# A change to a kernel

A Trainium2 kernel in Tile. Each change is traced through the code before it is run; then its result is given, and at the end why.

## The inputs

From the reference program:

~~~python
D_MODEL = 1024
BATCH = 1
SEQ = 1024
DEPTH = 1
N_MIXERS = 4
NORM_EPS = 1e-6
GLA_HEADS = 4
GLA_DK = D_MODEL // 2
GLA_DV = D_MODEL
GLA_RANK = 16
GLA_TAU = 16.0
GLA_CHUNK = 64
GLA_IN = 2 * GLA_DK + 2 * GLA_DV + GLA_RANK
RWKV_HEAD = 64
RWKV_HEADS = D_MODEL // RWKV_HEAD
RWKV_DECAY_RANK = 64
RWKV_A_RANK = 64
RWKV_GATE_RANK = 128
RWKV_GN_EPS = 64e-5
RWKV_SHIFT_MIXES = 6
SB_HEADS = 16
SB_HEAD_DIM = D_MODEL // SB_HEADS
SB_BLOCK = 128
ML_HEADS = 4
ML_DK = D_MODEL // 2
ML_DV = D_MODEL
ML_CHUNK = 64
ML_IN = 2 * ML_DK + 2 * ML_DV + 2 * ML_HEADS
FFN_DIM = 2816
CONV_WIDTH = 3
kernel_name = "hybrid_gla_rwkv7_stickbreak_mlstm_trunk"
~~~

The reference program's inputs, by name, type and shape:

~~~text
x: float32 [1, 1024, 1024]
l0_norm1: float32 [1024]
l0_gla_w_in: float32 [1024, 3088]
l0_gla_w_alpha_up: float32 [16, 512]
l0_gla_b_alpha: float32 [512]
l0_gla_out_norm: float32 [1024]
l0_gla_w_out: float32 [1024, 1024]
l0_norm2: float32 [1024]
l0_ffn_w_up: float32 [1024, 5632]
l0_ffn_conv_w: float32 [3, 5632]
l0_ffn_conv_b: float32 [5632]
l0_ffn_w_down: float32 [2816, 1024]
l1_norm1: float32 [1024]
l1_rwkv_mu: float32 [6, 1024]
l1_rwkv_w_rkv: float32 [3, 1024, 1024]
l1_rwkv_w0: float32 [1024]
l1_rwkv_w1: float32 [1024, 64]
l1_rwkv_w2: float32 [64, 1024]
l1_rwkv_a0: float32 [1024]
l1_rwkv_a1: float32 [1024, 64]
l1_rwkv_a2: float32 [64, 1024]
l1_rwkv_g1: float32 [1024, 128]
l1_rwkv_g2: float32 [128, 1024]
l1_rwkv_k_k: float32 [1024]
l1_rwkv_k_a: float32 [1024]
l1_rwkv_r_k: float32 [1024]
l1_rwkv_gn_g: float32 [1024]
l1_rwkv_gn_b: float32 [1024]
l1_rwkv_w_out: float32 [1024, 1024]
l1_norm2: float32 [1024]
l1_ffn_w_up: float32 [1024, 5632]
l1_ffn_conv_w: float32 [3, 5632]
l1_ffn_conv_b: float32 [5632]
l1_ffn_w_down: float32 [2816, 1024]
l2_norm1: float32 [1024]
l2_sb_w_qkv: float32 [1024, 3072]
l2_sb_w_out: float32 [1024, 1024]
l2_norm2: float32 [1024]
l2_ffn_w_up: float32 [1024, 5632]
l2_ffn_conv_w: float32 [3, 5632]
l2_ffn_conv_b: float32 [5632]
l2_ffn_w_down: float32 [2816, 1024]
l3_norm1: float32 [1024]
l3_ml_w_in: float32 [1024, 3080]
l3_ml_b_if: float32 [8]
l3_ml_out_norm: float32 [1024]
l3_ml_w_out: float32 [1024, 1024]
l3_norm2: float32 [1024]
l3_ffn_w_up: float32 [1024, 5632]
l3_ffn_conv_w: float32 [3, 5632]
l3_ffn_conv_b: float32 [5632]
l3_ffn_w_down: float32 [2816, 1024]
final_norm: float32 [1024]
~~~

## The kernel

This version passes the check below. Parts that the changes do not touch are left out, as marked.

~~~python
from contextlib import ExitStack, nullcontext
import concourse.bass as bass
import concourse.tile as tile
from concourse import mybir
from concourse._compat import with_exitstack
F32 = mybir.dt.float32
F32R = mybir.dt.float32r
I32 = mybir.dt.int32
AF = mybir.ActivationFunctionType
ALU = mybir.AluOpType
PSUM = bass.MemoryType.PSUM
P = 128
S = 1024
D = 1024
KT = D // P
H = 4
DK = 128
DV = 256
RANK = 16
VA = 256 + 2 * RANK
TAU = 16.0
FF = 2816
NF = FF // P
EPS = 1e-6
NG = S // P
N_WARM = 8
RAW = 4
Y_POOL = (1, 3, 5)
Y_DVE = (6,)
SQ_HP = 5
Q1_A = 2
Q1_B = 3
HALF = 512
U_QK = 0
U_V = U_QK + 2 * H
U_R = U_V + 2 * H
U_O = U_R + 8
U_F = U_O + 8
N_UNITS = U_F + 3 * NF
POOL_SPLIT = {U_F, U_F + 1, U_F + 2, U_F + 3, U_F + 4, U_F + 5}
V_N1 = 0
V_BA = V_N1 + KT
V_CW = V_BA + H
V_CB = V_CW + 6 * NF
N_VEC = V_CB + 2 * NF
@with_exitstack
def gla_convffn_kernel(
    ctx: ExitStack,
    tc: tile.TileContext,
    xT: bass.AP,
# ... lines 51 to 54 left out
    vec: bass.AP,
    bcs: bass.AP,
    cst: bass.AP,
    out: bass.AP,
):
    nc = tc.nc
    const = ctx.enter_context(tc.tile_pool(name="const", bufs=1))
    big = ctx.enter_context(tc.tile_pool(name="big", bufs=1))
    wp = ctx.enter_context(tc.tile_pool(name="wp", bufs=1))
    dram = ctx.enter_context(tc.tile_pool(name="dram", bufs=1, space=bass.MemoryType.DRAM))
    T = big.tile([P, 12, 4, HALF], F32R, name="T")
    def load_unit(i):
        raw = wp.tile([P, 1024], F32, name="raw", tag="raw", bufs=RAW)
        nc.sync.dma_start(out=raw, in_=w[i])
        return raw
    def split_unit(raw, eng):
        hi = wp.tile([P, 1024], F32R, name="whi", tag="whi", bufs=5)
        lo = wp.tile([P, 1024], F32R, name="wlo", tag="wlo", bufs=5)
        nc.scalar.copy(out=hi, in_=raw)
        eng.tensor_tensor(out=lo, in0=raw, in1=hi.bitcast(F32), op=ALU.subtract)
        return hi, lo
    def unit(i):
        return split_unit(load_unit(i), nc.gpsimd if i in POOL_SPLIT else nc.vector)
    def mm3(outs, ah, al, bh, bl, start, stop):
        n = len(outs)
        for j in range(n):
            nc.tensor.matmul(out=outs[j], lhsT=ah, rhs=bh[j], start=start, stop=False)
        for j in range(n):
            nc.tensor.matmul(out=outs[j], lhsT=ah, rhs=bl[j], start=False, stop=False)
        for j in range(n):
            nc.tensor.matmul(out=outs[j], lhsT=al, rhs=bh[j], start=False, stop=stop)
    def hid(half, kt, hl):
        return half * 4 + (kt // 4) * 2 + hl
    n1_sb = const.tile([P, KT], F32, name="n1_sb")
    vec_sb = const.tile([P, N_VEC], F32, name="vec_sb")
    ident = const.tile([P, P], F32, name="ident")
    mask = const.tile([P, P], F32, name="mask")
    ones = const.tile([P, P], F32, name="ones")
    mhalf = const.tile([P, 8], F32, name="mhalf")
    nc.gpsimd.memset(ones, 1.0)
    nc.gpsimd.memset(mhalf, -0.5)
    ones_r = const.tile([P, P], F32R, name="ones_r")
    warm = const.tile([P, 1], F32, name="warm")
    nc.scalar.activation(out=warm, in_=ones[:, 0:1], func=AF.Exp)
    nc.scalar.copy(out=ones_r, in_=ones)
    ss_o = const.tile([P, H * NG], F32, name="ss_o")
    rstd_o = const.tile([P, H * NG], F32, name="rstd_o")
    ss_2 = const.tile([P, NG], F32, name="ss_2")
    rstd_2 = const.tile([P, NG], F32, name="rstd_2")
    rstd_1 = const.tile([P, NG], F32, name="rstd_1")
    def rsqrt(dst, ss, n):
        k = ss.shape[-1]
        nc.gpsimd.tensor_scalar(out=dst, in0=ss, scalar1=1.0 / n, scalar2=EPS, op0=ALU.mult, op1=ALU.add)
        nc.gpsimd.tensor_tensor(out=dst, in0=dst, in1=mhalf[:, 0:k], op=ALU.pow)
    o_dram = dram.tile([P, NG, D], F32, name="o_dram")
    gla_stack = ExitStack()
    ps_stack = ExitStack()
    pa_stack = ExitStack()
    pa = [ctx.enter_context(tc.tile_pool(name="pa0", bufs=1, space=PSUM)),
          pa_stack.enter_context(tc.tile_pool(name="pa1", bufs=1, space=PSUM, side="right"))]
    sm = ps_stack.enter_context(tc.tile_pool(name="sm", bufs=4, space=PSUM))
    gb = gla_stack.enter_context(tc.tile_pool(name="gb", bufs=1))
    early = ExitStack()
    def mm_psum(i, shape, name):
        return pa[i].tile(shape, F32, name=name, tag=f"mm{i}")
    g1 = early.enter_context(tc.tile_pool(name="g1", bufs=1, side="right"))
    rstd_bc = g1.tile([P, S], F32, name="rstd_bc")
    ast = g1.tile([P, S], F32R, name="ast")
    ust = g1.tile([P, 4 * P], F32R, name="ust")
    sqsum = g1.tile([P, S], F32, name="sqsum", tag="tmp1")
    def tmp2():
        return g1.tile([P, S], F32, name="tmp2", tag="tmp2")
    w_ps = sm.tile([P, P], F32, name="w_ps", tag="sm")
    for _ in range(N_WARM):
        nc.tensor.matmul(out=w_ps, lhsT=ones, rhs=ones, start=True, stop=True)
    q_ps = mm_psum(0, [P, S], "q_ps")
    k_ps = mm_psum(1, [P, S], "k_ps")
    for kt in range(KT):
        i_hi, i_lo = hid(0, kt, 0), hid(0, kt, 1)
        gain = n1_sb[:, kt:kt + 1]
        if kt == 0:
            raw = g1.tile([P, S], F32, name="raw0", tag="q_f")
            nc.sync.dma_start(out=raw[:, 0:HALF], in_=xT[kt, :, 0:HALF])
            nc.sync.dma_start(out=n1_sb, in_=vec[:, V_N1:V_N1 + KT])
            wr = [wp.tile([P, 1024], F32, name="raw", tag="raw", bufs=RAW) for _ in range(2)]
            wh = [wp.tile([P, 1024], F32R, name="whi", tag="whi", bufs=5) for _ in range(2)]
            wl = [wp.tile([P, 1024], F32R, name="wlo", tag="wlo", bufs=5) for _ in range(2)]
# ... lines 142 to 145 left out
        else:
            if kt == 2:
                raw = g1.tile([P, S], F32, name="raw2", tag="k_f")
            else:
                raw = wp.tile([P, S], F32, name="raw", tag="raw", bufs=RAW)
# ... lines 151 to 172 left out
        with tc.high_priority() if kt >= SQ_HP else nullcontext():
            if kt == 0:
                nc.scalar.activation(out=sqsum, in_=raw, func=AF.Square)
            else:
                sq = g1.tile([P, S], F32, name="sq", tag="tmp2" if kt % 2 else "q_f")
# ... lines 178 to 180 left out
        for ps, whi, wlo in ((q_ps, wh[0], wl[0]), (k_ps, wh[1], wl[1])):
# ... lines 182 to 188 left out
    war = g1.tile([P, KT, RANK], F32, name="war")
# ... lines 190 to 193 left out
    nc.scalar.copy(out=wva[:, :, DV:DV + RANK], in_=war)
    nc.vector.tensor_tensor(out=wva[:, :, DV + RANK:VA], in0=war, in1=wva[:, :, DV:DV + RANK].bitcast(F32),
                            op=ALU.subtract)
    for j in range(2):
        raw = load_unit(U_V + j).rearrange("p (k c) -> p k c", c=DV)
        hi = wva[:, 4 * j:4 * j + 4, 0:DV]
        lo = wp.tile([P, 4, DV], F32R, name="wlo", tag="wlo", bufs=5)
        nc.scalar.copy(out=hi, in_=raw)
# ... lines 202 to 205 left out
    def evac_qk(q_ps, k_ps):
        q_f = g1.tile([P, S], F32, name="q_f")
        k_f = g1.tile([P, S], F32, name="k_f")
        nc.vector.scalar_tensor_tensor(out=q_f, in0=q_ps, scalar=DK ** -0.5, in1=rstd_bc,
                                       op0=ALU.mult, op1=ALU.mult)
        nc.vector.tensor_tensor(out=k_f, in0=k_ps, in1=rstd_bc, op=ALU.mult)
        return q_f, k_f
    vhi = T[:, 8, :, :].rearrange("p a (b c) -> p (a b) c", c=DV)
    vlo = T[:, 9, :, :].rearrange("p a (b c) -> p (a b) c", c=DV)
    a32 = g1.tile([P, NG, 2 * RANK], F32, name="a32")
    def v_evac(tok, v_ps):
        rs = rstd_1[:, tok:tok + 1]
        nc.scalar.activation(out=vhi[:, tok, :], in_=v_ps, func=AF.Copy, scale=rs)
        nc.vector.scalar_tensor_tensor(out=vlo[:, tok, :], in0=v_ps, scalar=rs,
                                       in1=vhi[:, tok, :].bitcast(F32), op0=ALU.mult, op1=ALU.subtract)
    def va_mm(tok):
        ps = sm.tile([P, HALF], F32, name="va_ps", tag="sm")
        cs = slice((tok % 4) * P, (tok % 4) * P + P)
        for kt in range(KT):
            xh, xl = (T[:, hid(tok // 4, kt, i), kt % 4, cs] for i in range(2))
            nc.tensor.matmul(out=ps[:, 0:VA], lhsT=xh, rhs=wva[:, kt, :], start=kt == 0, stop=False)
            nc.tensor.matmul(out=ps[:, 0:DV], lhsT=xh, rhs=wvl[kt // 4][:, kt % 4, :], start=False, stop=False)
            nc.tensor.matmul(out=ps[:, 0:DV + RANK], lhsT=xl, rhs=wva[:, kt, 0:DV + RANK], start=False,
                             stop=kt == KT - 1)
        return ps
    def va_evac(tok, ps):
        v_evac(tok, ps[:, 0:DV])
        nc.scalar.activation(out=a32[:, tok, :], in_=ps[:, DV:VA], func=AF.Copy, scale=rstd_1[:, tok:tok + 1])
    ss_1 = const.tile([P, NG], F32, name="ss_1")
    ET = mybir.EngineType
    with tc.manual_schedule(engines={ET.PE, ET.Activation, ET.DVE}):
        st_ps = sm.tile([P, NG], F32, name="st_ps", tag="sm")
# ... lines 238 to 240 left out
        nc.scalar.copy(out=ss_1, in_=st_ps)
        rsqrt(rstd_1, ss_1, D)
        va_ps = [va_mm(tok) for tok in range(3)]
        rhl = [const.tile([P, NG], F32R, name=f"rhl{i}") for i in range(2)]
        nc.vector.tensor_copy(out=rhl[0], in_=rstd_1)
        nc.vector.tensor_tensor(out=rhl[1], in0=rstd_1, in1=rhl[0].bitcast(F32), op=ALU.subtract)
        diag = [g1.tile([P, S], F32R, name=f"diag{i}", tag=f"tmp{i + 1}") for i in range(2)]
# ... lines 248 to 252 left out
        for n in range(2):
            b_ps = sm.tile([P, HALF], F32, name="b_ps", tag="sm")
# ... lines 255 to 262 left out
    for tok in (2, 3):
        va_evac(tok, va_ps[tok])
    for tok in range(4, NG):
        va_evac(tok, va_mm(tok))
    uraw = g1.tile([P, 4 * P], F32, name="uraw", tag="tmp2")
    nc.sync.dma_start(out=uraw, in_=wau)
    nc.scalar.copy(out=ust, in_=uraw)
    nc.vector.tensor_tensor(out=ust[32:64, :], in0=uraw[32:64, :], in1=ust[32:64, :].bitcast(F32),
                            op=ALU.subtract)
    arep = g1.tile([P, NG, P], F32, name="arep", tag="tmp1")
    nc.gpsimd.memset(arep, 0.0)
    nc.vector.tensor_tensor(out=arep.rearrange("p g (r c) -> p g r c", c=32)[:, :, 0:3, 0:RANK],
                            in0=a32[:, :, 0:RANK].unsqueeze(2).broadcast_to([P, NG, 3, RANK]),
                            in1=a32[:, :, RANK:].unsqueeze(2).broadcast_to([P, NG, 3, RANK]), op=ALU.add)
    def qk_mm(ps, ww, kts):
        for kt in kts:
            ks = slice(kt * P, kt * P + P)
            mm3([ps[:, 0:HALF], ps[:, HALF:S]], ww[0][:, ks], ww[1][:, ks],
                [T[:, hid(n, kt, 0), kt % 4, :] for n in range(2)],
                [T[:, hid(n, kt, 1), kt % 4, :] for n in range(2)],
                kt == 0, kt == KT - 1)
    def z_mm(h, n):
        z_ps = sm.tile([P, HALF], F32, name="z_ps", tag="sm")
        z_i = nc.tensor.matmul(out=z_ps, lhsT=ust[:, h * P:(h + 1) * P], rhs=ast[:, n * HALF:(n + 1) * HALF],
                               start=True, stop=True)
        return z_ps, z_i
    w_q1 = unit(U_QK + 2)
    ps_q1 = mm_psum(0, [P, S], "qk_ps")
    with tc.manual_schedule(engines={ET.PE}):
        qk_mm(ps_q1, w_q1, range(0, Q1_A))
        for n in range(2):
            at_ps = sm.tile([P, 4, P], F32, name="at_ps", tag="sm")
# ... lines 295 to 302 left out
    for i in range(2):
        t = gb.tile([P, P], F32, name=f"sc_f{i}")
        nc.gpsimd.memset(t, 0.0)
        sc_f.append(t)
    kT = gb.tile([P, 2, NG, P], F32R, name="kT")
    sc_n = 0
    for h in range(H):
# ... lines 310 to 322 left out
        t1 = g1.tile([P, S], F32, name="t1", tag="tmp1")
# ... lines 324 to 338 left out
        cg = gb.tile([P, NG], F32, name="cg", bufs=2)
# ... lines 340 to 352 left out
        for f, hi, lo in ((q_f, qhi, qlo), (k_f, khi, klo)):
            nc.scalar.copy(out=hi, in_=f)
            nc.vector.tensor_tensor(out=lo, in0=f, in1=hi.bitcast(F32), op=ALU.subtract)
        for q4 in range(2):
            kt_ps = sm.tile([P, 4, P], F32, name="kt_ps", tag="sm")
# ... lines 358 to 379 left out
        def scores(g):
            nonlocal sc_n
            gs = slice(g * P, (g + 1) * P)
            s_ps = sm.tile([P, P], F32, name="s_ps", tag="sm")
# ... lines 384 to 387 left out
            sch = gb.tile([P, P], F32R, name="sch", bufs=2)
            scl = gb.tile([P, P], F32R, name="scl", bufs=2)
# ... lines 390 to 392 left out
        def state(g, U):
            u_ps = sm.tile([P, DV], F32, name="u_ps", tag="sm")
            mm3([u_ps], kT[:, 0, g, :], kT[:, 1, g, :], [vhi[:, g, :]], [vlo[:, g, :]], True, True)
            Un = gb.tile([P, DV], F32, name="U", tag="U", bufs=2)
# ... lines 397 to 402 left out
            shi = gb.tile([P, DV], F32R, name="shi", bufs=2)
            slo = gb.tile([P, DV], F32R, name="slo", bufs=2)
# ... lines 405 to 409 left out
        st = (None, None, None)
        o_sb = None
        for g in range(NG):
            gs = slice(g * P, (g + 1) * P)
            stn = state(g, st[0]) if g < NG - 1 else None
            scn = scores(g + 1) if g < NG - 1 else None
            o_ps = sm.tile([P, DV], F32, name="o_ps", tag="sm")
            mm3([o_ps], sc[0], sc[1], [vhi[:, g, :]], [vlo[:, g, :]], True, g == 0)
            if g > 0:
                mm3([o_ps], qhi[:, gs], qlo[:, gs], [st[1]], [st[2]], False, True)
            if g % 2 == 0:
                o_sb = gb.tile([P, 2, DV], F32, name="o_sb", bufs=2)
            nc.vector.tensor_copy(out=o_sb[:, g % 2, :], in_=o_ps)
            junk = gb.tile([P, DV], F32, name="junk")
            nc.scalar.activation(out=junk, in_=o_ps, func=AF.Square,
                                 accum_out=ss_o[:, h * NG + g:h * NG + g + 1])
            if g % 2 == 1:
                nc.gpsimd.dma_start(out=o_dram[:, g - 1:g + 1, h * DV:(h + 1) * DV], in_=o_sb)
            sc, st = scn, stn
        rsqrt(rstd_o[:, h * NG:(h + 1) * NG], ss_o[:, h * NG:(h + 1) * NG], DV)
    pa_stack.close()
    rst = ExitStack()
    pr = rst.enter_context(tc.tile_pool(name="pr", bufs=2, space=PSUM, side="right"))
    rp = rst.enter_context(tc.tile_pool(name="rp", bufs=2, side="right"))
    onb = rp.tile([P, D], F32, name="nbc", tag="nbc", bufs=1)
    nc.gpsimd.dma_start(out=onb, in_=bcs[0])
    gla_stack.close()
    x2p = ctx.enter_context(tc.tile_pool(name="x2p", bufs=1))
    x2 = x2p.tile([P, NG, D], F32, name="x2")
    def gidx(c, half):
        return (8 + 2 * half) if c == 0 else 2 * half
    for c in range(2):
        wr = [unit(U_R + 4 * c + j) for j in range(4)]
        for tok in range(NG):
            ps = pr.tile([P, HALF], F32, name="r_ps", tag="r")
            half, cs = tok // 4, slice((tok % 4) * P, (tok % 4) * P + P)
            for kt in range(KT):
                whi, wlo = wr[kt // 2]
                wc = slice((kt % 2) * HALF, (kt % 2 + 1) * HALF)
                mm3([ps], T[:, hid(half, kt, 0), kt % 4, cs], T[:, hid(half, kt, 1), kt % 4, cs],
                    [whi[:, wc]], [wlo[:, wc]], kt == 0, kt == KT - 1)
            og = rp.tile([P, HALF], F32, name="og", bufs=3)
            nc.gpsimd.dma_start(out=og, in_=o_dram[:, tok, c * HALF:(c + 1) * HALF])
            nc.gpsimd.tensor_tensor(out=og, in0=og, in1=onb[:, c * HALF:(c + 1) * HALF], op=ALU.mult)
            sr = rp.tile([P, HALF], F32, name="sr", tag="h2")
            nc.scalar.activation(out=sr, in_=ps, func=AF.Silu, scale=rstd_1[:, tok:tok + 1])
            for hh in range(2):
                col = (2 * c + hh) * NG + tok
                hs = slice(hh * DV, (hh + 1) * DV)
                nc.vector.scalar_tensor_tensor(out=og[:, hs], in0=og[:, hs], scalar=rstd_o[:, col:col + 1],
                                               in1=sr[:, hs], op0=ALU.mult, op1=ALU.mult)
            gt_ps = sm.tile([P, 4, P], F32, name="gt_ps", tag="sm")
            for vt in range(4):
                nc.tensor.transpose(out=gt_ps[:, vt, :], in_=og[:, vt * P:(vt + 1) * P], identity=ident)
            gi = gidx(c, half)
            nc.scalar.copy(out=T[:, gi, :, cs], in_=gt_ps)
            nc.vector.tensor_tensor(out=T[:, gi + 1, :, cs], in0=gt_ps, in1=T[:, gi, :, cs].bitcast(F32),
                                    op=ALU.subtract)
            if c == 1 and tok % 2:
                nc.gpsimd.dma_start(out=x2[:, tok - 1:tok + 1, :],
                                    in_=xt[(tok - 1) * P:(tok + 1) * P, :].rearrange("(a p) d -> p a d", p=P))
    n2b = rp.tile([P, D], F32, name="nbc", tag="nbc", bufs=1)
    nc.gpsimd.dma_start(out=n2b, in_=bcs[1])
    for n in range(2):
        wo = [unit(U_O + 4 * n + j) for j in range(4)]
        ns = slice(n * HALF, (n + 1) * HALF)
        for tok in range(NG):
            ps = pr.tile([P, HALF], F32, name="o_ps2", tag="r")
            half, cs = tok // 4, slice((tok % 4) * P, (tok % 4) * P + P)
            for vt in range(KT):
                whi, wlo = wo[vt // 2]
                wc = slice((vt % 2) * HALF, (vt % 2 + 1) * HALF)
                gi = gidx(vt // 4, half)
                mm3([ps], T[:, gi, vt % 4, cs], T[:, gi + 1, vt % 4, cs],
                    [whi[:, wc]], [wlo[:, wc]], vt == 0, vt == KT - 1)
            nc.vector.tensor_tensor(out=x2[:, tok, ns], in0=ps, in1=x2[:, tok, ns], op=ALU.add)
            if n == 0:
                continue
            h2 = rp.tile([P, D], F32, name="h2", tag="h2")
            nc.scalar.activation(out=h2, in_=x2[:, tok, :], func=AF.Square, accum_out=ss_2[:, tok:tok + 1])
            rsqrt(rstd_2[:, tok:tok + 1], ss_2[:, tok:tok + 1], D)
            nc.vector.scalar_tensor_tensor(out=h2, in0=x2[:, tok, :], scalar=rstd_2[:, tok:tok + 1], in1=n2b,
                                           op0=ALU.mult, op1=ALU.mult)
            for qd in range(2):
                t_ps = sm.tile([P, 4, P], F32, name="t_ps", tag="sm")
                for dt in range(4):
                    dd = qd * 4 + dt
                    nc.tensor.transpose(out=t_ps[:, dt, :], in_=h2[:, dd * P:(dd + 1) * P], identity=ident)
                hi = 4 + half * 4 + qd * 2
                nc.scalar.copy(out=T[:, hi, :, cs], in_=t_ps)
                nc.vector.tensor_tensor(out=T[:, hi + 1, :, cs], in0=t_ps, in1=T[:, hi, :, cs].bitcast(F32),
                                        op=ALU.subtract)
    rst.close()
    ps_stack.close()
    fp = ctx.enter_context(tc.tile_pool(name="fp", bufs=1))
    pf = [ctx.enter_context(tc.tile_pool(name="pf0", bufs=1, space=PSUM, side="right")),
          ctx.enter_context(tc.tile_pool(name="pf1", bufs=2, space=PSUM))]
    fnb = fp.tile([P, D], F32, name="fnb")
    nc.gpsimd.dma_start(out=fnb, in_=bcs[2])
    ps_n = 0
    def psum(name):
        nonlocal ps_n
        i = ps_n % 4
        ps_n += 1
        if i == 0:
            return mm_psum(0, [P, S], name)
        return pf[i > 1].tile([P, S], F32, name=name, tag=f"f{i > 1}")
    def up_proj(f):
        ww = [unit(U_F + 3 * f + j) for j in range(2)]
        ps = [psum("u_ps2") for _ in range(2)]
        order = [(0, [0, 1]), (1, [0, 1])] if f > 0 else [(0, [0]), (1, [0]), (0, [1]), (1, [1])]
        for j, ns in order:
            whi, wlo = ww[j]
            for kt in range(KT):
                ks = slice(kt * P, kt * P + P)
                idx = [4 + 4 * n + (kt // 4) * 2 for n in ns]
                mm3([ps[j][:, n * HALF:(n + 1) * HALF] for n in ns], whi[:, ks], wlo[:, ks],
                    [T[:, i, kt % 4, :] for i in idx], [T[:, i + 1, kt % 4, :] for i in idx],
                    kt == 0, kt == KT - 1)
        return ps
    def conv(f, j, ps):
        ft = f + j * NF
        c = fp.tile([P, S], F32, name="cv", tag="cv", bufs=3)
        cw = [vec_sb[:, V_CW + 3 * ft + i:V_CW + 3 * ft + i + 1] for i in range(3)]
        nc.scalar.activation(out=c, in_=ps, func=AF.Identity, scale=cw[2], bias=vec_sb[:, V_CB + ft:V_CB + ft + 1])
        nc.vector.scalar_tensor_tensor(out=c[:, 1:S], in0=ps[:, 0:S - 1], scalar=cw[1], in1=c[:, 1:S],
                                       op0=ALU.mult, op1=ALU.add)
        nc.vector.scalar_tensor_tensor(out=c[:, 2:S], in0=ps[:, 0:S - 2], scalar=cw[0], in1=c[:, 2:S],
                                       op0=ALU.mult, op1=ALU.add)
        return c
    def down_mm(pair, wd, tok, outs, cols):
        ts = slice(tok * P, (tok + 1) * P)
        for i, f in enumerate(pair):
            ah = T[:, f % 4, 0:2, :].rearrange("p a t -> p (a t)")[:, ts]
            al = T[:, f % 4, 2:4, :].rearrange("p a t -> p (a t)")[:, ts]
            whi, wlo = wd[i]
            mm3(outs, ah, al, [whi[:, c] for c in cols], [wlo[:, c] for c in cols], i == 0, i == len(pair) - 1)
    def down(pair, last):
        wd = [unit(U_F + 3 * f + 2) for f in pair]
        for tok in range(NG):
            if last and tok == NG - 1:
                down_end(pair, wd, tok)
                return
            ps = psum("d_ps")
            cols = [slice(0, HALF), slice(HALF, S)]
            down_mm(pair, wd, tok, [ps[:, c] for c in cols], cols)
            nc.vector.tensor_tensor(out=x2[:, tok, :], in0=ps, in1=x2[:, tok, :], op=ALU.add)
            if not last:
                continue
            y = y_tile(tok)
            rs = rstd_2[:, tok:tok + 1]
            nc.scalar.activation(out=ps, in_=x2[:, tok, :], func=AF.Square, accum_out=ss_2[:, tok:tok + 1])
            rsqrt(rs, ss_2[:, tok:tok + 1], D)
            eng = nc.gpsimd if tok in Y_POOL else nc.vector
            eng.tensor_tensor(out=y, in0=x2[:, tok, :], in1=fnb, op=ALU.mult)
            if tok in Y_DVE:
                nc.vector.tensor_scalar(out=y, in0=y, scalar1=rs, scalar2=None, op0=ALU.mult)
            else:
                nc.scalar.activation(out=y, in_=y, func=AF.Copy, scale=rs)
            nc.sync.dma_start(out=out[tok * P:(tok + 1) * P, :], in_=y)
    def y_tile(tok):
        if tok % 2:
            return fp.tile([P, S], F32, name="y", tag="cv", bufs=3)
        return wp.tile([P, S], F32, name="y", tag="raw", bufs=RAW)
    def down_end(pair, wd, tok):
        cols = [slice(0, HALF), slice(HALF, HALF + 256), slice(HALF + 256, S)]
        y = y_tile(tok)
        rs = rstd_2[:, tok:tok + 1]
        part = const.tile([P, 4], F32, name="part")
        outs = [psum("d_ps")[:, 0:c.stop - c.start] for c in cols]
        for n, c in enumerate(cols):
            down_mm(pair, wd, tok, [outs[n]], [c])
            nc.vector.tensor_tensor(out=x2[:, tok, c], in0=outs[n], in1=x2[:, tok, c], op=ALU.add)
            nc.scalar.activation(out=y[:, c], in_=x2[:, tok, c], func=AF.Square, accum_out=part[:, n:n + 1])
            nc.vector.tensor_tensor(out=x2[:, tok, c], in0=x2[:, tok, c], in1=fnb[:, c], op=ALU.mult)
        nc.gpsimd.tensor_tensor(out=part[:, 0:1], in0=part[:, 0:1], in1=part[:, 1:2], op=ALU.add)
        nc.gpsimd.tensor_scalar(out=part[:, 0:1], in0=part[:, 0:1], scalar1=1.0 / D, scalar2=EPS,
                                op0=ALU.mult, op1=ALU.add)
        nc.gpsimd.tensor_scalar(out=rs, in0=part[:, 2:3], scalar1=1.0 / D, scalar2=part[:, 0:1],
                                op0=ALU.mult, op1=ALU.add)
        nc.gpsimd.tensor_tensor(out=rs, in0=rs, in1=mhalf[:, 0:1], op=ALU.pow)
        for c in (slice(0, HALF), slice(HALF, S)):
            nc.vector.tensor_scalar(out=y[:, c], in0=x2[:, tok, c], scalar1=rs, scalar2=None, op0=ALU.mult)
            nc.sync.dma_start(out=out[tok * P:(tok + 1) * P, c], in_=y[:, c])
    for f in range(NF):
        pg, pu = up_proj(f)
        cg_ = conv(f, 0, pg)
        nc.scalar.activation(out=cg_, in_=cg_, func=AF.Silu)
        cu = conv(f, 1, pu)
        nc.vector.tensor_tensor(out=cg_, in0=cg_, in1=cu, op=ALU.mult)
        hi, lo = T[:, f % 4, 0:2, :], T[:, f % 4, 2:4, :]
        cv = cg_.rearrange("p (a t) -> p a t", a=2)
        nc.scalar.copy(out=hi, in_=cv)
        nc.vector.tensor_tensor(out=lo, in0=cv, in1=hi.bitcast(F32), op=ALU.subtract)
        if f % 2 == 1 and f >= 3:
            down((f - 3, f - 2), False)
    down((NF - 2, NF - 1), True)
_INS = ["xT", "xt", "w", "wa", "wau", "vec", "bcs", "cst"]
def _pack(inputs):
    import numpy as np
    f = {k: np.asarray(v) for k, v in inputs.items()}
    x = f["x"][0]
    wi = f["l0_gla_w_in"]
    w = np.zeros((N_UNITS, P, 1024), np.float32)
    def cols(m, a, n):
        k = m.shape[0] // P
        return m[:, a:a + n].reshape(k, P, n).transpose(1, 0, 2)
    for h in range(H):
        w[U_QK + 2 * h] = cols(wi, h * DK, DK).reshape(P, 1024)
        w[U_QK + 2 * h + 1] = cols(wi, 512 + h * DK, DK).reshape(P, 1024)
        w[U_V + 2 * h:U_V + 2 * h + 2] = cols(wi, 1024 + h * DV, DV).reshape(P, 2, 1024).transpose(1, 0, 2)
    wau = np.zeros((P, 4 * P), np.float32)
    for r in range(0, P, 32):
        wau[r:r + RANK] = f["l0_gla_w_alpha_up"]
    for c in range(2):
        w[U_R + 4 * c:U_R + 4 * c + 4] = cols(wi, 2048 + c * HALF, HALF).reshape(P, 4, 1024).transpose(1, 0, 2)
        w[U_O + 4 * c:U_O + 4 * c + 4] = (
            cols(f["l0_gla_w_out"], c * HALF, HALF).reshape(P, 4, 1024).transpose(1, 0, 2))
    up, dn = f["l0_ffn_w_up"], f["l0_ffn_w_down"]
    for i in range(NF):
        w[U_F + 3 * i] = cols(up, i * P, P).reshape(P, 1024)
        w[U_F + 3 * i + 1] = cols(up, FF + i * P, P).reshape(P, 1024)
        w[U_F + 3 * i + 2] = dn[i * P:(i + 1) * P]
    vec = np.concatenate([
        f["l0_norm1"].reshape(KT, P).T,
        f["l0_gla_b_alpha"].reshape(H, P).T,
        f["l0_ffn_conv_w"].reshape(3, 2 * NF, P).transpose(2, 1, 0).reshape(P, 6 * NF),
        f["l0_ffn_conv_b"].reshape(2 * NF, P).T,
    ], axis=1)
    bcs = np.stack([np.broadcast_to(f[k], (P, D)) for k in ("l0_gla_out_norm", "l0_norm2", "final_norm")])
    cst = np.stack([np.eye(P, dtype=np.float32), np.triu(np.ones((P, P), np.float32))])
    return dict(xT=x.T.reshape(KT, P, S), xt=x, w=w, wa=cols(wi, 3072, RANK).reshape(P, KT * RANK), wau=wau, vec=vec, bcs=bcs, cst=cst)
def kernel(**inputs):
# ... lines 643 to 650 left out
    for name in _INS:
        a = _np.ascontiguousarray(packed[name])
        arrays[f"in_{name}_dram"] = a
        args.append(nc.dram_tensor(f"in_{name}_dram", a.shape, _mybir.dt.from_np(a.dtype), kind="ExternalInput").ap())
    o = nc.dram_tensor("out_0_dram", (S, D), _mybir.dt.float32, kind="ExternalOutput").ap()
# ... lines 656 to 660 left out
~~~

## The check

Each version is built for the chip and then run in the instruction-level simulator with its race detector on. The run must end, and the outputs must be finite and agree with the reference within bounds. A version can fail by a data race, a semaphore race, a deadlock, NaN or inf, wrong values, a read of memory that it has not written, or a refusal by the build. The simulator fills memory that was never written with NaN and refuses most reads of bytes that still belong to an earlier tile. Tile gives a tile its slot at its first write; tiles of one tag take their slots in the order in which the code first writes them, while other ready work may be reordered; a deadlock over slots is found when the kernel is built.

## Change 1, to the kernel above

~~~diff
--- before.py
+++ after.py
@@ -24,6 +24,7 @@
 EPS = 1e-6
 NG = S // P
 N_WARM = 8
+NPLAIN = 2
 RAW = 4
 Y_POOL = (1, 3, 5)
 Y_DVE = (6,)
@@ -59,8 +60,9 @@
 ):
     nc = tc.nc
     const = ctx.enter_context(tc.tile_pool(name="const", bufs=1))
-    big = ctx.enter_context(tc.tile_pool(name="big", bufs=1))
     wp = ctx.enter_context(tc.tile_pool(name="wp", bufs=1))
+    big_stack = ExitStack()
+    big = big_stack.enter_context(tc.tile_pool(name="big", bufs=1))
     dram = ctx.enter_context(tc.tile_pool(name="dram", bufs=1, space=bass.MemoryType.DRAM))
     T = big.tile([P, 12, 4, HALF], F32R, name="T")
     def load_unit(i):
@@ -107,12 +109,14 @@
         nc.gpsimd.tensor_scalar(out=dst, in0=ss, scalar1=1.0 / n, scalar2=EPS, op0=ALU.mult, op1=ALU.add)
         nc.gpsimd.tensor_tensor(out=dst, in0=dst, in1=mhalf[:, 0:k], op=ALU.pow)
     o_dram = dram.tile([P, NG, D], F32, name="o_dram")
+    x2_dram = dram.tile([P, NG, D], F32, name="x2_dram")
+    h_dram = dram.tile([P, NF, S], F32, name="h_dram")
     gla_stack = ExitStack()
     ps_stack = ExitStack()
     pa_stack = ExitStack()
-    pa = [ctx.enter_context(tc.tile_pool(name="pa0", bufs=1, space=PSUM)),
+    sm = ps_stack.enter_context(tc.tile_pool(name="sm", bufs=4, space=PSUM))
+    pa = [pa_stack.enter_context(tc.tile_pool(name="pa0", bufs=1, space=PSUM)),
           pa_stack.enter_context(tc.tile_pool(name="pa1", bufs=1, space=PSUM, side="right"))]
-    sm = ps_stack.enter_context(tc.tile_pool(name="sm", bufs=4, space=PSUM))
     gb = gla_stack.enter_context(tc.tile_pool(name="gb", bufs=1))
     early = ExitStack()
     def mm_psum(i, shape, name):
@@ -434,7 +438,8 @@
     onb = rp.tile([P, D], F32, name="nbc", tag="nbc", bufs=1)
     nc.gpsimd.dma_start(out=onb, in_=bcs[0])
     gla_stack.close()
-    x2p = ctx.enter_context(tc.tile_pool(name="x2p", bufs=1))
+    x2_stack = ExitStack()
+    x2p = x2_stack.enter_context(tc.tile_pool(name="x2p", bufs=1))
     x2 = x2p.tile([P, NG, D], F32, name="x2")
     def gidx(c, half):
         return (8 + 2 * half) if c == 0 else 2 * half
@@ -485,6 +490,7 @@
             nc.vector.tensor_tensor(out=x2[:, tok, ns], in0=ps, in1=x2[:, tok, ns], op=ALU.add)
             if n == 0:
                 continue
+            nc.sync.dma_start(out=x2_dram[:, tok, :], in_=x2[:, tok, :])
             h2 = rp.tile([P, D], F32, name="h2", tag="h2")
             nc.scalar.activation(out=h2, in_=x2[:, tok, :], func=AF.Square, accum_out=ss_2[:, tok:tok + 1])
             rsqrt(rstd_2[:, tok:tok + 1], ss_2[:, tok:tok + 1], D)
@@ -501,109 +507,309 @@
                                         op=ALU.subtract)
     rst.close()
     ps_stack.close()
-    fp = ctx.enter_context(tc.tile_pool(name="fp", bufs=1))
-    pf = [ctx.enter_context(tc.tile_pool(name="pf0", bufs=1, space=PSUM, side="right")),
-          ctx.enter_context(tc.tile_pool(name="pf1", bufs=2, space=PSUM))]
-    fnb = fp.tile([P, D], F32, name="fnb")
-    nc.gpsimd.dma_start(out=fnb, in_=bcs[2])
-    ps_n = 0
-    def psum(name):
-        nonlocal ps_n
-        i = ps_n % 4
-        ps_n += 1
-        if i == 0:
-            return mm_psum(0, [P, S], name)
-        return pf[i > 1].tile([P, S], F32, name=name, tag=f"f{i > 1}")
-    def up_proj(f):
-        ww = [unit(U_F + 3 * f + j) for j in range(2)]
-        ps = [psum("u_ps2") for _ in range(2)]
-        order = [(0, [0, 1]), (1, [0, 1])] if f > 0 else [(0, [0]), (1, [0]), (0, [1]), (1, [1])]
-        for j, ns in order:
-            whi, wlo = ww[j]
-            for kt in range(KT):
-                ks = slice(kt * P, kt * P + P)
-                idx = [4 + 4 * n + (kt // 4) * 2 for n in ns]
-                mm3([ps[j][:, n * HALF:(n + 1) * HALF] for n in ns], whi[:, ks], wlo[:, ks],
-                    [T[:, i, kt % 4, :] for i in idx], [T[:, i + 1, kt % 4, :] for i in idx],
-                    kt == 0, kt == KT - 1)
-        return ps
-    def conv(f, j, ps):
+    x2_stack.close()
+    pf = ctx.enter_context(tc.tile_pool(name="pf", bufs=1, space=PSUM, reuse_waits="tile"))
+    up_stack = ExitStack()
+    up = up_stack.enter_context(tc.tile_pool(name="up", bufs=1, reuse_waits="tile"))
+    def bank(name):
+        return pf.tile([P, HALF], F32, name=name, tag="pf", bufs=8)
+    H0, H1 = slice(0, HALF), slice(HALF, S)
+    T2 = up.tile([P, 2, 4, HALF], F32R, name="T2")
+    ncw = const.tile([P, 3 * NF], F32, name="ncw")
+    nc.vector.tensor_scalar(out=ncw, in0=vec_sb[:, V_CW + 3 * NF:V_CW + 6 * NF], scalar1=-1.0, scalar2=None,
+                            op0=ALU.mult)
+    def xop(i):
+        return T[:, i], T[:, i + 1]
+    X11, X21, X12, X22 = xop(4), xop(6), xop(8), xop(10)
+    XT1, XT3, XT4, XT2 = xop(0), xop(2), xop(8), (T2[:, 0], T2[:, 1])
+    def y_tile(name):
+        return up.tile([P, S], F32, name=name, tag="y", bufs=4)
+    def cv_tile(name):
+        return up.tile([P, S], F32, name=name, tag="cv", bufs=3)
+    def sum_tile(name):
+        return up.tile([P, S], F32, name=name, tag="su", bufs=2)
+    def split(dst_hi, dst_lo, src, sign=1.0):
+        if sign == 1.0:
+            nc.scalar.copy(out=dst_hi, in_=src)
+            nc.vector.tensor_tensor(out=dst_lo, in0=src, in1=dst_hi.bitcast(F32), op=ALU.subtract)
+        else:
+            nc.scalar.activation(out=dst_hi, in_=src, func=AF.Copy, scale=sign)
+            nc.vector.scalar_tensor_tensor(out=dst_lo, in0=src, scalar=sign, in1=dst_hi.bitcast(F32),
+                                           op0=ALU.mult, op1=ALU.subtract)
+    def hilo():
+        return (wp.tile([P, S], F32R, name="whi", tag="whi", bufs=5),
+                wp.tile([P, S], F32R, name="wlo", tag="wlo", bufs=5))
+    def pool_add(out, a, b, op=ALU.add):
+        nc.gpsimd.tensor_tensor(out=out, in0=a, in1=b, op=op)
+    def prod(out, w, half, x, start):
+        whi, wlo = w
+        xh, xl = x
+        for kt in range(4):
+            ks = slice(half * HALF + kt * P, half * HALF + (kt + 1) * P)
+            for j, (a, b) in enumerate(((whi, xh), (whi, xl), (wlo, xh))):
+                nc.tensor.matmul(out=out, lhsT=a[:, ks], rhs=b[:, kt, :], start=start and kt == 0 and j == 0,
+                                 stop=kt == 3 and j == 2, skip_group_check=True)
+    def conv(f, j, y):
         ft = f + j * NF
-        c = fp.tile([P, S], F32, name="cv", tag="cv", bufs=3)
-        cw = [vec_sb[:, V_CW + 3 * ft + i:V_CW + 3 * ft + i + 1] for i in range(3)]
-        nc.scalar.activation(out=c, in_=ps, func=AF.Identity, scale=cw[2], bias=vec_sb[:, V_CB + ft:V_CB + ft + 1])
-        nc.vector.scalar_tensor_tensor(out=c[:, 1:S], in0=ps[:, 0:S - 1], scalar=cw[1], in1=c[:, 1:S],
+        c = cv_tile("cv")
+        cwt = ncw[:, 3 * f:3 * f + 3] if j and f >= NPLAIN else vec_sb[:, V_CW + 3 * ft:V_CW + 3 * ft + 3]
+        cw = [cwt[:, i:i + 1] for i in range(3)]
+        nc.scalar.activation(out=c, in_=y, func=AF.Identity, scale=cw[2], bias=vec_sb[:, V_CB + ft:V_CB + ft + 1])
+        nc.vector.scalar_tensor_tensor(out=c[:, 1:S], in0=y[:, 0:S - 1], scalar=cw[1], in1=c[:, 1:S],
                                        op0=ALU.mult, op1=ALU.add)
-        nc.vector.scalar_tensor_tensor(out=c[:, 2:S], in0=ps[:, 0:S - 2], scalar=cw[0], in1=c[:, 2:S],
+        nc.vector.scalar_tensor_tensor(out=c[:, 2:S], in0=y[:, 0:S - 2], scalar=cw[0], in1=c[:, 2:S],
                                        op0=ALU.mult, op1=ALU.add)
         return c
-    def down_mm(pair, wd, tok, outs, cols):
-        ts = slice(tok * P, (tok + 1) * P)
-        for i, f in enumerate(pair):
-            ah = T[:, f % 4, 0:2, :].rearrange("p a t -> p (a t)")[:, ts]
-            al = T[:, f % 4, 2:4, :].rearrange("p a t -> p (a t)")[:, ts]
-            whi, wlo = wd[i]
-            mm3(outs, ah, al, [whi[:, c] for c in cols], [wlo[:, c] for c in cols], i == 0, i == len(pair) - 1)
-    def down(pair, last):
-        wd = [unit(U_F + 3 * f + 2) for f in pair]
+    def gate(f, cg_, cu):
+        nc.scalar.activation(out=cg_, in_=cg_, func=AF.Silu)
+        nc.vector.tensor_tensor(out=cg_, in0=cg_, in1=cu, op=ALU.mult)
+        nc.sync.dma_start(out=h_dram[:, f, :], in_=cg_)
+    def plain_mm(f):
+        ww = [unit(U_F + 3 * f + j) for j in range(2)]
+        ps = [[bank("u_ps") for _ in range(2)] for _ in range(2)]
+        last = f == NPLAIN - 1
+        for n in ((1, 0) if last else (0, 1)):
+            for j in range(2):
+                for kh in range(2):
+                    prod(ps[j][n], ww[j], kh, ((X11, X21), (X12, X22))[n][kh], kh == 0)
+        return ps
+    def plain_end(f, ps):
+        c = []
+        for j in range(2):
+            y = y_tile("y")
+            for n in range(2):
+                nc.scalar.copy(out=y[:, n * HALF:(n + 1) * HALF], in_=ps[j][n])
+            c.append(conv(f, j, y))
+        gate(f, *c)
+    def w_prep(f):
+        rg, ru = load_unit(U_F + 3 * f), load_unit(U_F + 3 * f + 1)
+        g1 = hilo()
+        split(g1[0], g1[1], rg)
+        s12, s34 = sum_tile("s12"), sum_tile("s34")
+        pool_add(s12[:, H0], ru[:, H0], ru[:, H1])
+        pool_add(s12[:, H1], s12[:, H0], rg[:, H0])
+        g2 = hilo()
+        split(g2[0], g2[1], s12)
+        pool_add(s34[:, H0], rg[:, H0], ru[:, H0])
+        pool_add(s34[:, H1], s12[:, H1], rg[:, H1])
+        g3 = hilo()
+        split(g3[0], g3[1], s34)
+        g4 = hilo()
+        split(g4[0][:, H0], g4[1][:, H0], ru[:, H1])
+        return g1, g2, g3, g4
+    with tc.manual_schedule(engines={ET.PE}):
+        ps0 = plain_mm(0)
+        plain_end(0, ps0)
+        t4 = []
+        for kt in range(4):
+            ra, rb = cv_tile("ra"), cv_tile("rb")
+            for r, i in ((ra, 4), (rb, 6)):
+                pool_add(r.rearrange("p (a t) -> p a t", a=2), T[:, i:i + 5:4, kt, :].bitcast(F32),
+                         T[:, i + 1:i + 6:4, kt, :].bitcast(F32))
+            t13, t24 = sum_tile("t13"), y_tile("t24")
+            nc.vector.tensor_tensor(out=t13[:, H0], in0=ra[:, H0], in1=ra[:, H1], op=ALU.subtract)
+            nc.vector.tensor_tensor(out=t13[:, H1], in0=rb[:, H1], in1=ra[:, H1], op=ALU.subtract)
+            nc.vector.scalar_tensor_tensor(out=t24[:, H0], in0=t13[:, H1], scalar=-1.0, in1=ra[:, H0],
+                                           op0=ALU.mult, op1=ALU.subtract)
+            nc.vector.scalar_tensor_tensor(out=t24[:, H1], in0=t24[:, H0], scalar=-1.0, in1=rb[:, H0],
+                                           op0=ALU.mult, op1=ALU.subtract)
+            split(T[:, 0:3:2, kt, :], T[:, 1:4:2, kt, :], t13.rearrange("p (a t) -> p a t", a=2))
+            split(T2[:, 0, kt, :], T2[:, 1, kt, :], t24[:, H0])
+            t4.append(t24)
+        for f in range(1, NPLAIN):
+            psf = plain_mm(f)
+            if f == NPLAIN - 1:
+                for kt in range(4):
+                    split(XT4[0][:, kt, :], XT4[1][:, kt, :], t4[kt][:, H1])
+            plain_end(f, psf)
+        def finish_products(st):
+            f, xb, zb, wf, yg, yu = st
+            g1, g2, g3, g4 = wf
+            def p4():
+                prod(xb, g4, 0, XT4, False)
+                nc.scalar.copy(out=yu[:, H0], in_=xb)
+            def q3():
+                prod(zb, g3, 1, X22, False)
+                nc.vector.tensor_tensor(out=yg[:, H1], in0=zb, in1=yg[:, H1], op=ALU.add)
+                cu = conv(f, 1, yu)
+                gate(f, conv(f, 0, yg), cu)
+            return p4, q3
+        prev = None
+        for f in range(NPLAIN, NF + 1):
+            p4, q3 = finish_products(prev) if prev else (lambda: None, lambda: None)
+            if f == NF:
+                p4()
+                q3()
+                break
+            wf = w_prep(f)
+            g1, g2, g3, g4 = wf
+            xb, zb, yb = bank("xb"), bank("zb"), bank("yb")
+            yg, yu = y_tile("yg"), y_tile("yu")
+            prod(xb, g1, 0, X11, True)
+            nc.scalar.copy(out=yg[:, H0], in_=xb)
+            p4()
+            prod(zb, g2, 0, XT1, True)
+            q3()
+            prod(xb, g2, 1, XT2, False)
+            nc.scalar.copy(out=yg[:, H1], in_=xb)
+            prod(yb, g1, 1, X21, True)
+            nc.vector.tensor_tensor(out=yg[:, H0], in0=yb, in1=yg[:, H0], op=ALU.add)
+            prod(xb, g3, 0, XT3, False)
+            nc.scalar.copy(out=yu[:, H1], in_=xb)
+            nc.vector.tensor_tensor(out=yu[:, H1], in0=zb, in1=yu[:, H1], op=ALU.add)
+            prev = (f, xb, zb, wf, yg, yu)
+    up_stack.close()
+    big_stack.close()
+    dn = ctx.enter_context(tc.tile_pool(name="dn", bufs=1, reuse_waits="tile"))
+    NP2 = NF // 2
+    hA = dn.tile([P, NP2, S], F32, name="hA")
+    ch = dn.tile([P, NP2, S], F32, name="ch")
+    x2 = dn.tile([P, NG, D], F32, name="x2")
+    fnb = dn.tile([P, D], F32, name="fnb")
+    part = const.tile([P, NG], F32, name="part")
+    def raw_tile(name):
+        return wp.tile([P, S], F32, name=name, tag="raw", bufs=RAW)
+    def rh_tile(name):
+        return dn.tile([P, HALF], F32, name=name, tag="rh", bufs=6)
+    def wd(i):
+        return w[U_F + 3 * i + 2]
+    def ld(dst, src):
+        nc.sync.dma_start(out=dst, in_=src)
+        return dst
+    def q1_prep(i):
+        r = raw_tile("ab")
+        ld(r[:, H0], h_dram[:, i, H0])
+        ld(r[:, H1], wd(i)[:, H0])
+        g = hilo()
+        split(g[0], g[1], r)
+        return g
+    def p5_prep(i):
+        ld(hA[:, i, :], h_dram[:, i, :])
+        a22 = ld(rh_tile("a22"), h_dram[:, NP2 + i, H1])
+        b = ld(raw_tile("b1"), wd(i))
+        c = ch[:, i, :]
+        nc.vector.tensor_tensor(out=c[:, H0], in0=hA[:, i, H1], in1=a22, op=ALU.add)
+        pool_add(c[:, H1], b[:, H0], b[:, H1], ALU.subtract)
+        g = hilo()
+        split(g[0], g[1], c)
+        return g
+    def p6_prep(i):
+        b22 = ld(rh_tile("b22"), wd(NP2 + i)[:, H1])
+        c = ch[:, i, :]
+        nc.vector.tensor_tensor(out=c[:, H0], in0=c[:, H0], in1=hA[:, i, H0], op=ALU.add)
+        pool_add(c[:, H1], c[:, H1], b22)
+        g = hilo()
+        split(g[0][:, H0], g[1][:, H0], c[:, H0])
+        split(g[0][:, H1], g[1][:, H1], c[:, H1], -1.0)
+        return g
+    def q3_prep(i):
+        b22 = ld(rh_tile("b22"), wd(NP2 + i)[:, H1])
+        a12 = ld(rh_tile("a12"), h_dram[:, NP2 + i, H0])
+        c = ch[:, i, :]
+        nc.vector.tensor_tensor(out=c[:, H0], in0=c[:, H0], in1=a12, op=ALU.add)
+        g = hilo()
+        split(g[0][:, H0], g[1][:, H0], c[:, H0])
+        split(g[0][:, H1], g[1][:, H1], b22)
+        return g
+    def q7_prep(i):
+        b12 = ld(rh_tile("b12"), wd(i)[:, H1])
+        b22 = ld(rh_tile("b22"), wd(NP2 + i)[:, H1])
+        r = raw_tile("s3")
+        nc.vector.tensor_tensor(out=r[:, H0], in0=hA[:, i, H0], in1=hA[:, i, H1], op=ALU.add)
+        pool_add(r[:, H1], b22, b12, ALU.subtract)
+        g = hilo()
+        split(g[0], g[1], r)
+        return g
+    def q2_prep(i):
+        r = raw_tile("ab")
+        ld(r[:, H0], h_dram[:, NP2 + i, H0])
+        ld(r[:, H1], wd(NP2 + i)[:, H0])
+        g = hilo()
+        split(g[0], g[1], r)
+        return g
+    def p4_prep(i):
+        r = raw_tile("ab")
+        ld(r[:, H0], h_dram[:, NP2 + i, H1])
+        b21 = ld(rh_tile("b21"), wd(NP2 + i)[:, H0])
+        pool_add(r[:, H1], ch[:, i, H1], b21, ALU.subtract)
+        g = hilo()
+        split(g[0], g[1], r)
+        return g
+    def down_mm(out, g, t, start, stop):
+        ghi, glo = g
+        ts = slice(t * P, (t + 1) * P)
+        for j, (a, b) in enumerate(((ghi, ghi), (ghi, glo), (glo, ghi))):
+            nc.tensor.matmul(out=out, lhsT=a[:, ts], rhs=b[:, H1], start=start and j == 0, stop=stop and j == 2,
+                             skip_group_check=True)
+    def load_x2():
         for tok in range(NG):
-            if last and tok == NG - 1:
-                down_end(pair, wd, tok)
-                return
-            ps = psum("d_ps")
-            cols = [slice(0, HALF), slice(HALF, S)]
-            down_mm(pair, wd, tok, [ps[:, c] for c in cols], cols)
-            nc.vector.tensor_tensor(out=x2[:, tok, :], in0=ps, in1=x2[:, tok, :], op=ALU.add)
-            if not last:
-                continue
-            y = y_tile(tok)
-            rs = rstd_2[:, tok:tok + 1]
-            nc.scalar.activation(out=ps, in_=x2[:, tok, :], func=AF.Square, accum_out=ss_2[:, tok:tok + 1])
-            rsqrt(rs, ss_2[:, tok:tok + 1], D)
-            eng = nc.gpsimd if tok in Y_POOL else nc.vector
-            eng.tensor_tensor(out=y, in0=x2[:, tok, :], in1=fnb, op=ALU.mult)
-            if tok in Y_DVE:
-                nc.vector.tensor_scalar(out=y, in0=y, scalar1=rs, scalar2=None, op0=ALU.mult)
+            nc.sync.dma_start(out=x2[:, tok, :], in_=x2_dram[:, tok, :])
+        nc.sync.dma_start(out=fnb, in_=bcs[2])
+    def gemm(banks, prep, start, tail, done, mid=None):
+        for i in range(NP2 - tail):
+            if mid and i == NP2 // 2:
+                mid()
+            g = prep(i)
+            for t in range(4):
+                down_mm(banks[t], g, t, start and i == 0, tail == 0 and i == NP2 - 1)
+        last = [prep(i) for i in range(NP2 - tail, NP2)]
+        for t in range(4):
+            for k, g in enumerate(last):
+                down_mm(banks[t], g, t, False, k == tail - 1)
+            done(t, banks[t])
+    def acc(half, col, op):
+        def done(t, ps):
+            xs = x2[:, 4 * half + t, col]
+            if op == ALU.add:
+                nc.vector.tensor_tensor(out=xs, in0=ps, in1=xs, op=ALU.add)
             else:
-                nc.scalar.activation(out=y, in_=y, func=AF.Copy, scale=rs)
-            nc.sync.dma_start(out=out[tok * P:(tok + 1) * P, :], in_=y)
-    def y_tile(tok):
-        if tok % 2:
-            return fp.tile([P, S], F32, name="y", tag="cv", bufs=3)
-        return wp.tile([P, S], F32, name="y", tag="raw", bufs=RAW)
-    def down_end(pair, wd, tok):
-        cols = [slice(0, HALF), slice(HALF, HALF + 256), slice(HALF + 256, S)]
-        y = y_tile(tok)
+                nc.vector.scalar_tensor_tensor(out=xs, in0=ps, scalar=-1.0, in1=xs, op0=ALU.mult, op1=ALU.add)
+        return done
+    def sumsq(tok, col, dst):
+        junk = raw_tile("junk")
+        nc.scalar.activation(out=junk[:, col], in_=x2[:, tok, col], func=AF.Square, accum_out=dst)
+    def out_half0(t, ps):
+        acc(0, H0, ALU.add)(t, ps)
+        rs = rstd_2[:, t:t + 1]
+        sumsq(t, slice(0, S), ss_2[:, t:t + 1])
+        rsqrt(rs, ss_2[:, t:t + 1], D)
+        xs = x2[:, t, :]
+        nc.vector.scalar_tensor_tensor(out=xs, in0=xs, scalar=rs, in1=fnb, op0=ALU.mult, op1=ALU.mult)
+        nc.sync.dma_start(out=out[t * P:(t + 1) * P, :], in_=xs)
+    def mid_half1(t, ps):
+        acc(1, H1, ALU.subtract)(t, ps)
+        tok = 4 + t
+        sumsq(tok, H1, part[:, tok:tok + 1])
+        pool_add(x2[:, tok, H1], x2[:, tok, H1], fnb[:, H1], ALU.mult)
+        nc.gpsimd.tensor_scalar(out=part[:, tok:tok + 1], in0=part[:, tok:tok + 1], scalar1=1.0 / D, scalar2=EPS,
+                                op0=ALU.mult, op1=ALU.add)
+    def out_half1(t, ps):
+        acc(1, H0, ALU.subtract)(t, ps)
+        tok = 4 + t
         rs = rstd_2[:, tok:tok + 1]
-        part = const.tile([P, 4], F32, name="part")
-        outs = [psum("d_ps")[:, 0:c.stop - c.start] for c in cols]
-        for n, c in enumerate(cols):
-            down_mm(pair, wd, tok, [outs[n]], [c])
-            nc.vector.tensor_tensor(out=x2[:, tok, c], in0=outs[n], in1=x2[:, tok, c], op=ALU.add)
-            nc.scalar.activation(out=y[:, c], in_=x2[:, tok, c], func=AF.Square, accum_out=part[:, n:n + 1])
-            nc.vector.tensor_tensor(out=x2[:, tok, c], in0=x2[:, tok, c], in1=fnb[:, c], op=ALU.mult)
-        nc.gpsimd.tensor_tensor(out=part[:, 0:1], in0=part[:, 0:1], in1=part[:, 1:2], op=ALU.add)
-        nc.gpsimd.tensor_scalar(out=part[:, 0:1], in0=part[:, 0:1], scalar1=1.0 / D, scalar2=EPS,
-                                op0=ALU.mult, op1=ALU.add)
-        nc.gpsimd.tensor_scalar(out=rs, in0=part[:, 2:3], scalar1=1.0 / D, scalar2=part[:, 0:1],
+        sumsq(tok, H0, ss_2[:, tok:tok + 1])
+        nc.gpsimd.tensor_scalar(out=rs, in0=ss_2[:, tok:tok + 1], scalar1=1.0 / D, scalar2=part[:, tok:tok + 1],
                                 op0=ALU.mult, op1=ALU.add)
         nc.gpsimd.tensor_tensor(out=rs, in0=rs, in1=mhalf[:, 0:1], op=ALU.pow)
-        for c in (slice(0, HALF), slice(HALF, S)):
-            nc.vector.tensor_scalar(out=y[:, c], in0=x2[:, tok, c], scalar1=rs, scalar2=None, op0=ALU.mult)
-            nc.sync.dma_start(out=out[tok * P:(tok + 1) * P, c], in_=y[:, c])
-    for f in range(NF):
-        pg, pu = up_proj(f)
-        cg_ = conv(f, 0, pg)
-        nc.scalar.activation(out=cg_, in_=cg_, func=AF.Silu)
-        cu = conv(f, 1, pu)
-        nc.vector.tensor_tensor(out=cg_, in0=cg_, in1=cu, op=ALU.mult)
-        hi, lo = T[:, f % 4, 0:2, :], T[:, f % 4, 2:4, :]
-        cv = cg_.rearrange("p (a t) -> p a t", a=2)
-        nc.scalar.copy(out=hi, in_=cv)
-        nc.vector.tensor_tensor(out=lo, in0=cv, in1=hi.bitcast(F32), op=ALU.subtract)
-        if f % 2 == 1 and f >= 3:
-            down((f - 3, f - 2), False)
-    down((NF - 2, NF - 1), True)
+        xs = x2[:, tok, :]
+        nc.scalar.activation(out=xs[:, H1], in_=xs[:, H1], func=AF.Copy, scale=rs)
+        nc.vector.scalar_tensor_tensor(out=xs[:, H0], in0=xs[:, H0], scalar=rs, in1=fnb[:, H0],
+                                       op0=ALU.mult, op1=ALU.mult)
+        for c in (H1, H0):
+            nc.sync.dma_start(out=out[tok * P:(tok + 1) * P, c], in_=xs[:, c])
+    def nop_done(t, ps):
+        return None
+    with tc.manual_schedule(engines={ET.PE}):
+        bx = [bank("bx") for _ in range(4)]
+        gemm(bx, q1_prep, True, 0, acc(0, H0, ALU.add), load_x2)
+        bz = [bank("bz") for _ in range(4)]
+        gemm(bz, p5_prep, True, 0, acc(1, H1, ALU.subtract))
+        gemm(bx, p6_prep, False, 0, acc(0, H1, ALU.add))
+        gemm(bz, q3_prep, False, 0, acc(0, H1, ALU.add))
+        gemm(bx, q7_prep, False, 0, mid_half1)
+        by = [bank("by") for _ in range(4)]
+        gemm(by, q2_prep, True, 0, out_half0)
+        gemm(bx, p4_prep, False, 3, out_half1)
 _INS = ["xT", "xt", "w", "wa", "wau", "vec", "bcs", "cst"]
 def _pack(inputs):
     import numpy as np
~~~

### Trace

1. Hunks in order.
- `NPLAIN = 2` is added.
- `big` (T) opens after `wp`, on `big_stack`.
- DRAM tiles `x2_dram`, `h_dram` are added; `sm` opens before `pa0`, and `pa0` joins `pa_stack`.
- `x2p` moves to `x2_stack`.
- A sync DMA stores `x2[:, tok, :]` to `x2_dram` when n == 1.
- The FFN is replaced by a seven-product scheme: PSUM pool `pf` (tag pf, 8 slots), pools `up` (T2, y×4, cv×3, su×2) and `dn` (hA, ch, x2, fnb, rh×6), with PE under `manual_schedule`.

2. Pool order and space. Does each pool close on top of its side? Left PSUM: sm, pa0; `pa_stack.close()` frees pa0, `ps_stack.close()` frees sm, so `pf` finds 8 banks for 8×2 KiB. Left SBUF: const, wp, big, then gb, x2p, up in turn, each closed before `big_stack.close()`. The DRAM pool opens after `big` in another memory. The close of `early` is in lines left out. Up phase: wp 56 + T 96 + T2 16 + y 16 + cv 12 + su 8 = 204 KiB = 208896 B. Printed const, each rounded up to 32 B: n1 32, vec 768, ident, mask, ones, ones_r 2048, mhalf 32, warm 32, ss_o, rstd_o 256, ss_2, rstd_2, rstd_1, ss_1 128, rhl 64, ncw 288, part 32 = 3680. The total is 212576 B. The Trainium skill, SBUF — State Buffer, gives about 208 KiB usable; taken as about 212,800 B, only some 200 B are spare. Down phase: 56 + 44 + 44 + 32 + 4 + 12 = 192 KiB plus const, which fits.

3. Slots before the main loop. y: f=0 takes two, freed by conv; four `t24` then hold all 4 slots until the XT4 splits. Those splits are written before `plain_end(1)` and need only the n=1 matmuls of `plain_mm(1)`, which read T[8], T[9] first through order (1, 0). X12 is dead after that; X22 = T[10], T[11] stays intact. `plain_mm(1)` needs whi slots 3, 4 and banks 5–8, all free, so the chain resolves. `T[:, 4:9:4]` picks 4, 8 and `T[:, 6:11:4]` picks 6, 10; `7:12:4` ends within 12. T[0..3] are overwritten after their w_out readers.

4. Does whi (5 slots) deadlock with four per trip? Label trip f's tiles g1..g4 and the next trip's g1'..g4'. PE order in the next trip: g1'(xb'), g4 (p4), g2'(zb'), g3 (q3), g2', g1', g3'. With g3, g4 held, three slots remain. g1 and g2 finish within their own trip, so g1', g2', g3' find room under a free pool. Under strict rotation, g1' takes the fifth slot, g2' takes g1's, g3' g2's, g4' g3's, freed at q3. g4' is first used a trip later. ScalarE code order places the g4' copy before `copy(yg[:, H0], xb')` and p4's copy; only PE is manually ordered. Even in code order, q3's matmul needs p4's matmul and zb's last reader, both dependent on the earlier trip alone. However `prod(zb', g2')` precedes q3 and needs a bank: that bank belonged to tiles two or more trips old, already released. `prod(xb', g1')` precedes p4 likewise. No cycle forms.

5. Other tags. raw (4): rg', ru' take two slots while rg, ru end at the g4 split. su (2): s12' waits on the s34 sum and g2 split of the earlier trip. y (4): yg, yu, yg', yu' are live; the first yg at f=2 waits for t24, PE-independent by then. cv: `cu`, then cg, two of three. Banks: three per trip, at most five or six live.

6. Accumulation after a read. `prod(xb, g2, 1, XT2, False)` adds onto xb after a ScalarE read. The Trainium skill, PSUM — Partial Sum Buffer, states that a stop flag leaves the written bits set and that a synchronised mid-group read is allowed. Each tile owns a bank, so no other start clears it.

7. Up algebra. Weights G1, G2 (rg halves), U1, U2. Tokens a, b: A1=X11, A2=X21, B1=X12, B2=X22. T1=A1−B1, T3=B2−B1, T2=−B2+B1−A1, T4=−T2−A2=B2−B1+A1−A2.
- yg[H0] = G1A1+G2A2. Right.
- s12 = [U1+U2, U1+U2+G1]; s34 = [G1+U1, U1+U2+G1+G2].
- xb2 = G1A1 + (G1+U1+U2)(B1−B2−A1). zb1 = (U1+U2)(A1−B1). xb2+zb1 = G1B1 − (G1+U1+U2)B2. Adding (ΣW)B2 gives G1B1+G2B2 = yg[H1]. Right.
- xb3 = xb2 + (G1+U1)(B2−B1); xb3+zb1 = G1B1 − G1B1 − U1B1 − U2B2 = −(U1B1+U2B2). zb is read here before q3 adds to it.
- xb3 expands to −(U1+U2)A1 + U2(B1−B2); adding U2·T4 gives −U1A1 − U2A2.
- yu is negated, and `ncw[:, 3*f:3*f+3]` holds the negated taps of ft = f+NF for f ≥ 2; the bias keeps its sign. g4 is written and read in H0 only.

8. Down algebra. h tiles i and 11+i: a11=h_i[H0], a21=h_i[H1], a12, a22 from tile 11+i; b11, b12 from wd(i), b21, b22 from wd(11+i).
- q1: bx=a11b11 → C11.
- p5: bz=(a21+a22)(b11−b12), subtracted from C22.
- p6: c0=a21+a22+a11=S, c1=b11−b12+b22=R; bx=a11b11−SR → C12.
- q3: bz+=(S+a12)b22 → C12. Sum: a11b11 −S(b11−b12) −Sb22 +(S−a11)(b11−b12)+Sb22+a12b22 = a11b12+a12b22. Right.
- q7: bx+=(a11+a21)(b22−b12). C22 = −bz5 − bx. With D=b11−b12: −(a21+a22)D − a11b11 + SD + Sb22 − (a11+a21)(b22−b12) = −a11b12 + a22b22 + (a11+a21)b12 = a21b12+a22b22. Right.
- q2: a12b21 completes C11; `out_half0` follows both C12 updates.
- p4: bx7 = a11b11 − SD − a22b22 − (a11+a21)b12 = −a21b11 − a22D − a22b22 = −a21b11 − a22R; adding a22(R−b21) and negating gives a21b11+a22b21. `ch[:, i, H1]` still holds +R, since the sign went only into the split.

9. bx and bz take all 8 banks; `by` waits for bz, released by the q3 `done` adds on VectorE, whose q3 matmuls precede on PE. With tail 0, `last` is empty and `done` runs after trip 10. With tail 3, three hi/lo pairs are live of five. `load_x2` runs at i = 5 of q1, before the first `acc`. `h_dram` and `x2_dram` are written wholly before their reads, as Tile tiles with tracked accesses. `junk[:, col]` is only written. Norm for tokens 4–7: H1 squares are taken before the fnb multiply, EPS enters once through `part`, and `rs` scales both halves.

10. Operands. GpSimd adds touch SBUF only; each VectorE instruction has at most one PSUM input. Matmul operands are float32r written by the split instructions; moving size is 512. Neighbours `scalar.copy(yu[:, H1], xb)` and the VectorE add from zb use different banks. What `reuse_waits="tile"` does is left open here; the verdict cannot rest on it. Summed operands keep the hi/lo split, so the rounding grows modestly.

11. Weighing. No certain fault was found: algebra, slots and first writes close. The remaining risks are the margin of some 200 B if left-out lines add const tiles, and the reuse of released pool space under `reuse_waits="tile"`. The riskiest new access is the overwrite of T[8], T[9] with XT4, closed by `for n in ((1, 0) if last else (0, 1))` with the split written after `plain_mm(f)`. The forecast is a pass.

Verdict before the run: it passes the check (chance of passing: 62 in 100).

### Result

The version passed the check.

## Why change 1 passed

A near version read memory that it had not written, or went out of bounds:

~~~text
RuntimeError: Attempt to read data for sbuf tensor x2_7035 (id: 764) accessed memory that's potentially conflicting with
  - T_66 (line 67, id: 6)
~~~

From that version to this one:

~~~diff
--- before.py
+++ after.py
@@ -742,6 +742,12 @@
             nc.tensor.matmul(out=out, lhsT=a[:, ts], rhs=b[:, H1], start=start and j == 0, stop=stop and j == 2,
                              skip_group_check=True)
-    def gemm(banks, prep, start, tail, done):
+    def load_x2():
+        for tok in range(NG):
+            nc.sync.dma_start(out=x2[:, tok, :], in_=x2_dram[:, tok, :])
+        nc.sync.dma_start(out=fnb, in_=bcs[2])
+    def gemm(banks, prep, start, tail, done, mid=None):
         for i in range(NP2 - tail):
+            if mid and i == NP2 // 2:
+                mid()
             g = prep(i)
             for t in range(4):
@@ -796,8 +802,5 @@
     with tc.manual_schedule(engines={ET.PE}):
         bx = [bank("bx") for _ in range(4)]
-        gemm(bx, q1_prep, True, 0, acc(0, H0, ALU.add))
-        for tok in range(NG):
-            nc.sync.dma_start(out=x2[:, tok, :], in_=x2_dram[:, tok, :])
-        nc.sync.dma_start(out=fnb, in_=bcs[2])
+        gemm(bx, q1_prep, True, 0, acc(0, H0, ALU.add), load_x2)
         bz = [bank("bz") for _ in range(4)]
         gemm(bz, p5_prep, True, 0, acc(1, H1, ALU.subtract))
~~~

The change moves the residual out to `x2_dram` and reads it back into a new `x2` in pool `dn`, opened after `big_stack.close()`, so it is placed in released space; the message shows it over bytes that T held in the near version. The first reader of the new tile is `nc.vector.tensor_tensor(out=xs, in0=ps, in1=xs, op=ALU.add)` in `acc(0, H0, ALU.add)`, which `gemm` calls as `done` after its product loop.

The deciding rule comes from how Tile traces code: a read is ordered after a write only if the write stands earlier in the code. The check adds that most reads of bytes still belonging to an earlier tile are refused, these adds' reads among them. Passing `load_x2` as `mid` keeps this right: `if mid and i == NP2 // 2: mid()` fires at i = 5 of 11 trips, so all eight token loads and `fnb` are traced before the first `done`.

The near version issued those loads after `gemm(bx, q1_prep, True, 0, acc(0, H0, ALU.add))` returned. Its adds read `x2` for tokens 0 to 3, columns H0, with no earlier write. The message matches: a read of `x2_7035` conflicting with `T_66`; the message does not name the reader, but those adds are the only reads of the new `x2` traced before the loads. On a chip (not run) the later load would overwrite the a11·b11 term. The simulator pass settles nothing about the chip.

The trace in hindsight. The forecast was right. Step 9 decided it: "`load_x2` runs at i = 5 of q1, before the first `acc`". Step 11 ranked the XT4 overwrite as riskiest, though the near version broke at `x2`.

The sum of the printed const tiles in step 2 holds on a recount: 32+768+2048+32+32+256+128+64+288+32 = 3680, so 212576 B of about 208 KiB stands.

Step 2 rested on left-out lines for the close of `early` and any further const tiles; step 10 left `reuse_waits="tile"` open. The pass settles both for the build and the simulator: the space fits and the reused pool space drew no conflict.

To carry over. When a tensor is parked in DRAM and reloaded into a new tile over released pool space, find the first read in traced order, including reads inside callbacks such as `done`, and check that the reload is traced before it.
